# A change to a kernel

A Trainium2 kernel in Tile. Each change is traced through the code before it is run; then its result is given, and at the end why.

## The inputs

From the reference program:

~~~python
D_MODEL = 1024
BATCH = 1
SEQ = 256
DEPTH = 2
CTX_LEN = 256
GRID_W = 64
QBLK = 128
ROPE_BASE = 10000.0
NORM_EPS = 1e-6
NEG_INF = -1e30
SWA_HEADS = 8
SWA_KV_HEADS = 2
SWA_HEAD_DIM = 64
SWA_WINDOW = 128
MLA_HEADS = 8
MLA_Q_RANK = 256
MLA_KV_RANK = 128
MLA_NOPE_DIM = 64
MLA_ROPE_DIM = 32
MLA_V_DIM = 64
DIFF_HEADS = 8
DIFF_HEAD_DIM = 64
DIFF_EPS = 1e-5
N_GROUPS = 4
EXPERTS_PER_GROUP = 8
N_EXPERTS = N_GROUPS * EXPERTS_PER_GROUP
TOP_K = 2
EXPERT_FF = 512
MOE_BLK = 128
AB_IN_WIDTHS = (SWA_HEADS * SWA_HEAD_DIM, SWA_KV_HEADS * SWA_HEAD_DIM, SWA_KV_HEADS * SWA_HEAD_DIM, MLA_Q_RANK, MLA_KV_RANK, MLA_ROPE_DIM)
AB_IN_WIDTH = 512 + 128 + 128 + 256 + 128 + 32
AB_OUT_WIDTH = SWA_HEADS * SWA_HEAD_DIM + MLA_HEADS * MLA_V_DIM
DIFF_IN_WIDTHS = (DIFF_HEADS * 2 * DIFF_HEAD_DIM, DIFF_HEADS * 2 * DIFF_HEAD_DIM, DIFF_HEADS * 2 * DIFF_HEAD_DIM)
DIFF_IN_WIDTH = 3 * DIFF_HEADS * 2 * DIFF_HEAD_DIM
DIFF_OUT_WIDTH = DIFF_HEADS * 2 * DIFF_HEAD_DIM
~~~

The reference program's inputs, by name, type and shape:

~~~text
x: float32 [1, 256, 1024]
c: float32 [1, 1024]
ctx: float32 [1, 256, 1024]
c_ctx: float32 [1024]
norm_mix: float32 [2, 1024]
norm_ffn: float32 [2, 1024]
ada_w: float32 [2, 1024, 6144]
ada_b: float32 [2, 6144]
ab_w_in: float32 [1, 1024, 1184]
mla_q_norm: float32 [1, 256]
mla_w_uq: float32 [1, 256, 768]
mla_kv_norm: float32 [1, 128]
mla_w_ukv: float32 [1, 128, 1024]
swa_sink: float32 [1, 8]
ab_w_out: float32 [1, 1024, 1024]
diff_w_in: float32 [1, 1024, 3072]
diff_lambda_q1: float32 [1, 64]
diff_lambda_k1: float32 [1, 64]
diff_lambda_q2: float32 [1, 64]
diff_lambda_k2: float32 [1, 64]
diff_subln: float32 [1, 128]
diff_w_out: float32 [1, 1024, 1024]
router_group_w: float32 [2, 1024, 4]
router_group_b: float32 [2, 4]
router_expert_w: float32 [2, 1024, 32]
router_expert_b: float32 [2, 32]
expert_w1: float32 [2, 32, 1024, 512]
expert_w3: float32 [2, 32, 1024, 512]
expert_w2: float32 [2, 32, 512, 1024]
final_norm: float32 [1024]
~~~

## The kernel

This version passes the check below. Parts that the changes do not touch are left out, as marked.

~~~python
import math
from contextlib import ExitStack
import numpy as np
import concourse.bass as bass
import concourse.tile as tile
from concourse import mybir
from concourse._compat import with_exitstack
F32 = mybir.dt.float32
F32R = mybir.dt.float32r
BF = mybir.dt.bfloat16
I32 = mybir.dt.int32
AF = mybir.ActivationFunctionType
ALU = mybir.AluOpType
AX = mybir.AxisListType
E = mybir.EngineType
P = 128
D = 1024
KC = 8
SEQ = 256
NTOK = 512
NE = 32
EPS = 1e-6
DEPS = 1e-5
MLA_SCALE = 96.0 ** -0.5
LAMBDA_INIT = 0.8 - 0.6 * math.exp(-0.3)
SM = {}
# ... lines 27 to 32 left out
NSM = _o
CN = {}
# ... lines 35 to 39 left out
NCN = _o
NS = 24
ADL = 3
DWO = (4, 5, 6, 8, 0, 7, 9, 1, 10, 2, 11, 3)
ADO = {0: (0, 1), 1: (2, 3, 4), 2: (5,), 3: (6,), 4: (7,)}
NFIX = (4, 4)
# ... lines 46 to 51 left out
    tiles = []
# ... lines 53 to 59 left out
TILES = [_tiles(4, (128,) + (96,) * 3 + (64,) * 7, "EBACEBCDBCE"), _tiles(4, (96,) + (64,) * 6, "ECEBECECE")]
NTS = [len(ts) for ts in TILES]
COLS = [[rw_ for t in ts for rw_ in t] for ts in TILES]
assert all(all(sum(w for _, w in t) == P for t in ts) for ts in TILES)
assert all(sorted(r for r, _ in c) == list(range(NE)) for c in COLS)
def _segs(tiles):
    res, c = [], 0
    for t in tiles:
        o, s = 0, []
        for _, w in t:
            s.append((c, o, w))
            c, o = c + 1, o + w
        res.append(s)
    return res
SEGS = [_segs(ts) for ts in TILES]
GROUPS = [[[0]] + [list(range(i, min(i + 2, n))) for i in range(1, n, 2)] for n in NTS]
class Buf:
    def __init__(self, tile_, shape, dt):
        self.t = tile_
        n = int(np.prod(shape))
        v = tile_[:, 0:n]
        if dt is not F32:
            v = v.bitcast(dt)
        if len(shape) == 2:
            v = v.rearrange("p (a b) -> p a b", a=shape[0])
        elif len(shape) == 3:
            v = v.rearrange("p (a b c) -> p a b c", a=shape[0], b=shape[1])
        self.v = v
@with_exitstack
def model_kernel(ctx: ExitStack, tc: tile.TileContext, xin, small, cst, ada0, adaw, win, wuq, wukv, wout0, dwin,
                 wout1, ew, out):
    nc = tc.nc
    PE, ACT, DVE, GP, SP = nc.tensor, nc.scalar, nc.vector, nc.gpsimd, nc.sync
    PSUM = bass.MemoryType.PSUM
    cp = ctx.enter_context(tc.tile_pool(name="cp", bufs=1))
    sp = ctx.enter_context(tc.tile_pool(name="sp", bufs=NS))
    up = ctx.enter_context(tc.tile_pool(name="up", bufs=9))
    tp = ctx.enter_context(tc.tile_pool(name="tp", bufs=6))
    psa = ctx.enter_context(tc.tile_pool(name="psa", bufs=4, space=PSUM))
    psb = ctx.enter_context(tc.tile_pool(name="psb", bufs=3, space=PSUM))
    psc = ctx.enter_context(tc.tile_pool(name="psc", bufs=1, space=PSUM))
# ... lines 101 to 104 left out
    def S(shape, dt=F32, kind="data"):
        st_[kind] += 1
        assert st_["data"] + st_["w"] <= NS, st_
        return Buf(sp.tile([P, 2048], F32, tag="s", name="s"), shape, dt)
    def free(n):
        st_["data"] -= n
    def freew(n):
        st_["w"] -= n
        pump()
    def budget(n):
        st_["budget"] = n
        pump()
    def plan(key, src, part=None):
        order[key] = len(stream)
        stream.append((key, src, part))
    def emit():
        key, src, part = stream[st_["next"]]
        assert not limits or st_["next"] < limits[0], key
        st_["next"] += 1
        if part != 1:
            ready[key] = S((2048,), kind="w").t
        b = ready[key]
        src = src() if callable(src) else src
        if part is not None:
            src, b = (x[:, part * 1024:(part + 1) * 1024] for x in (src, b))
        dst = b[:, 0:src.shape[1]] if len(src.shape) == 2 else b.rearrange("p (a n) -> p a n", a=src.shape[1])
        SP.dma_start(out=dst, in_=src)
    def pump():
        end = limits[0] if limits else len(stream)
        while st_["next"] < end:
            least = beyond[1] if beyond and st_["next"] >= beyond[0] else 0
            if stream[st_["next"]][2] != 1 and st_["w"] >= NS - max(st_["budget"], st_["data"], least):
                break
            emit()
    def use(key):
        while st_["next"] <= order[key]:
            emit()
        return ready.pop(key)
    def U(shape=(512,), dt=F32):
        return up.tile([P] + list(shape), dt, tag="u", name="u")
    def T(shape=(8,), dt=F32):
        return tp.tile([P] + list(shape), dt, tag="t", name="t")
    def psA():
        return psa.tile([P, 512], F32, tag="A", name="psA")
    def psB():
        return psb.tile([P, 512], F32, tag="B", name="psB")
    def psC():
        return psc.tile([P, 512], F32, tag="C", name="psC")
    sm = cp.tile([P, NSM - P], F32, name="sm")
    cs = {}
    def smv(n):
        return sm[:, SM[n][0]:SM[n][1]]
    def csv(n):
        return cs[0][:, CN[n][0]:CN[n][1]]
    def plan_moe(l):
        def src(c, i):
            if c < NFIX[l]:
                return ew[l, c, i]
            def f():
                if (l, c) not in eregs:
                    eregs[l, c] = nc.values_load(eid_i[0:1, c:c + 1], engines=[E.SP], min_val=0, max_val=NE - 1)
                return ew[l, bass.ds(eregs[l, c], 1), i].rearrange("a p n -> (a p) n")
            return f
# ... lines 168 to 175 left out
    def plan_ada(l, part, ks=range(KC)):
        for k in ks:
            plan(("ada", l, part, k), adaw[l, k * P:(k + 1) * P, part * 2048:(part + 1) * 2048])
    def plan_mod(md):
        for k in range(4):
            plan(("ada", 1, -md, k), adaw[1, 2 * k * P:2 * (k + 1) * P, md * D:(md + 1) * D]
                 .rearrange("(a p) n -> p a n", p=P))
# ... lines 183 to 215 left out
    for _ in range(6):
        emit()
    identR = cp.tile([P, P], F32R, name="identR")
    ident = identR.bitcast(F32)
    iota1 = smv("iota")
    eid_i = cp.tile([P, NE], I32, name="eid_i")
    cnE = cp.tile([P, 2, NE], F32, name="cnE")
    ones2 = cp.tile([P, 2], F32, name="ones2")
    DVE.memset(ones2, 1.0 / D)
    ones1 = cp.tile([P, 1], F32, name="ones1")
    DVE.memset(ones1, 1.0)
    onesM = ones1.to_broadcast([P, P])
    epst = cp.tile([P, 2], F32, name="epst")
# ... lines 229 to 232 left out
    UB = cp.tile([P, P], BF, name="UB")
    onesB = cp.tile([P, P], BF, name="onesB")
    DVE.memset(onesB, 1.0)
    zerosB = cp.tile([P, 76], BF, name="zerosB")
    DVE.memset(zerosB, 0.0)
    negsink = cp.tile([P, 8], F32, name="negsink")
    desc = cp.tile([P, 8], F32, name="desc")
    DVE.tensor_copy(identR, idt)
    sc2 = T((KC, 2))
    scS = cp.tile([P, KC, 32], F32, name="scS")
    ACT.activation(sc2.rearrange("p k s -> p (k s)"), smv("cT"), AF.Silu)
    DVE.tensor_copy(scS.rearrange("p k (s r) -> p k s r", s=2), sc2[:, :, :, None].to_broadcast([P, KC, 2, 16]))
    modT = cp.tile([P, 2, 6, KC, 2], F32, name="modT")
    Amod = cp.tile([P, 2, 2, KC, 2], F32, name="Amod")
# ... lines 247 to 263 left out
    def ada_a(c):
        w = use(("ada0", c)).rearrange("p (k n) -> p k n", k=KC)
        ps = psC()
        for k in range(KC):
            j = 32 * (k % 4)
            PE.matmul(ps[j:j + 32, 0:256], scS[:, k, :], w[:, k, :], start=(k < 4), stop=(k >= 4))
        freew(1)
        ev = U((256,))
        ACT.copy(ev, ps[:, 0:256])
        return ev
    def ada_b(c, ev):
        ps = psB()
        for m in range(2):
            PE.transpose(ps[:, m * P:(m + 1) * P], ev[:, m * P:(m + 1) * P], ident)
        md = modT[:, 0, 0:2, c, :]
        DVE.tensor_reduce(out=md, in_=ps[:, 0:256].rearrange("p (m j s r) -> p m s j r", m=2, j=4, s=2)[:, :, :, :, 0],
                          axis=AX.X, op=ALU.add)
        DVE.tensor_tensor(md, md, adab[:, 0, 0:2, c:c + 1].to_broadcast([P, 2, 2]), ALU.add)
        DVE.scalar_tensor_tensor(out=Amod[:, 0, 0, c, :], in0=modT[:, 0, 1, c, :], scalar=1.0,
                                 in1=gT[:, 0, c:c + 1].to_broadcast([P, 2]), op0=ALU.add, op1=ALU.mult)
# ... lines 284 to 302 left out
    fillq = [(0, 1, k) for k in range(KC)] + [(0, 2, k) for k in range(KC)] + [(1, 0, k) for k in range(ADL)]
    def fill(n=1):
        for _ in range(n):
            if 1 in ada_ps:
                ada_end()
            if fillq:
                ada_step(*fillq.pop(0))
    def fill_all():
        fill(len(fillq) + 1)
    HALF = (slice(0, SEQ), slice(SEQ, NTOK))
    def split(hi, lo, src, eng=DVE, first=None):
        if first is None:
            ACT.copy(hi, src)
        else:
            first.tensor_copy(hi, src)
        eng.tensor_tensor(lo, src, hi.bitcast(F32), ALU.subtract)
    def mm3(ps, n, lhs, rhs):
        for k in range(n):
            lh, ll = lhs(k)
            rh, rl = rhs(k)
            PE.matmul(ps, lh, rh, start=(k == 0), stop=False)
            PE.matmul(ps, lh, rl, start=False, stop=False)
            PE.matmul(ps, ll, rh, start=False, stop=(k == n - 1))
    class Splits:
        def __init__(self, specs):
            self.specs, self.made, self.i, self.j = specs, [], 0, 0
# ... lines 329 to 350 left out
        def make(self):
            n = self.i
            while self.i == n and n < len(self.specs):
                self.step()
        def get(self, more=True):
            if not self.made:
                self.make()
            r = self.made.pop(0)
            if more:
                self.make()
            return r
    def proj_step(pss, ws2, k, rhs, n):
        for j in range(len(pss)):
            s = slice((j % 2) * P, (j % 2 + 1) * P)
            wh, wl = (x[:, k, s] for x in ws2[j // 2])
            rh, rl = rhs(k)
            o = pss[j][:, 0:n]
            PE.matmul(o, wh, rh, start=(k == 0), stop=False)
            PE.matmul(o, wh, rl, start=False, stop=False)
            PE.matmul(o, wl, rh, start=False, stop=(k == KC - 1))
    xT = [S((4, NTOK)), S((4, NTOK))]
    xmap = {c: xT[c // 4].v[:, c % 4, :] for c in range(KC)}
    def xc(c):
        return xmap[c]
    rstd0 = cp.tile([P, 4], F32, name="rstd0")
# ... lines 376 to 383 left out
    def xtrans(t, h):
        ps = psB()
        for q in range(4):
            PE.transpose(ps[:, q * P:(q + 1) * P], xtok[t // 2].v[:, t % 2, (4 * h + q) * P:(4 * h + q + 1) * P], ident)
        DVE.tensor_copy(xT[h].v[:, :, t * P:(t + 1) * P], ps.rearrange("p (q n) -> p q n", q=4))
# ... lines 389 to 393 left out
    dg = U((4, P))
# ... lines 395 to 400 left out
    free(2)
    def h_mul(l, c, pr):
        xa = U()
        for s in range(2):
            DVE.scalar_tensor_tensor(out=xa[:, HALF[s]], in0=xc(c)[:, HALF[s]], scalar=Amod[:, l, 0, c, s:s + 1],
                                     in1=pr[s], op0=ALU.mult, op1=ALU.mult)
        return xa
    def h_hi(l, c, xa, hi):
        for s in range(2):
            ACT.activation(hi[:, HALF[s]], xa[:, HALF[s]], AF.Identity, bias=modT[:, l, 0, c, s:s + 1])
    def h_lo(l, c, xa, hi, lo, gp=False):
        for s in range(2):
            hs, b = HALF[s], modT[:, l, 0, c, s:s + 1]
            if s and gp:
                GP.tensor_scalar(xa[:, hs], xa[:, hs], b, None, op0=ALU.add)
                GP.tensor_tensor(lo[:, hs], xa[:, hs], hi[:, hs].bitcast(F32), ALU.subtract)
            else:
                DVE.scalar_tensor_tensor(out=lo[:, hs], in0=xa[:, hs], scalar=b, in1=hi[:, hs].bitcast(F32),
                                         op0=ALU.add, op1=ALU.subtract)
# ... lines 420 to 429 left out
    def kr_step(c, pk):
        for j in range(4):
            PE.matmul(pk[32 * j:32 * j + 32, :], krw[:, c + j, :], xas.pop(c + j), start=(c == 0), stop=(c == 4))
# ... lines 433 to 462 left out
    DVE.tensor_copy(UB, csv("U"))
    def rope_lat(ps, dst, p0, cosn, sinn):
        t = U((SEQ,))
        r = U((SEQ,))
        DVE.tensor_tensor(t[p0:P], ps[p0:P, 0:SEQ], csv(cosn)[p0:P], ALU.mult)
        for q in range(p0 // 32, 4):
            a, b = slice(32 * q, 32 * q + 32), slice(32 * (q ^ 1), 32 * (q ^ 1) + 32)
            DVE.tensor_tensor(r[b], ps[a, 0:SEQ], csv(sinn)[a], ALU.mult)
        DVE.tensor_tensor(dst[p0:P, 0:SEQ], t[p0:P], r[p0:P], ALU.add)
    Y = S((4, NTOK))
    def proj(ws, j):
        ps = psB()
        s = slice(j * P, (j + 1) * P)
        mm3(ps, KC, lambda k: (ws[0][:, k, s], ws[1][:, k, s]), hc3)
        return ps
# ... lines 478 to 486 left out
    X = S((4, NTOK), F32R)
    Z = S((4, NTOK), F32R)
# ... lines 489 to 491 left out
    def latent_sums(n, qs):
        if not pqs:
            pqs.append(psA())
        for t in range(4):
            for i, q in enumerate(qs):
                PE.matmul(pqs[0][:, n + 2 * t:n + 2 * t + 2], q[:, t * P:(t + 1) * P], ones2, start=(i == 0),
                          stop=(i == len(qs) - 1))
    def latent_stats():
        pq = pqs[0]
        rqv = T((2, 4))
        for n, m in ((0, D / 256), (1, D / 128)):
            ACT.activation(rqv[:, n, :], pq[:, 8 * n:8 * n + 8].rearrange("p (t r) -> p t r", r=2)[:, :, 0], AF.Sqrt,
                           bias=epst[:, 0:1], scale=m)
        ACT.activation(T((1,)), epst[:, 0:1], AF.Exp)
        DVE.reciprocal(rqv, rqv)
        for n in range(2):
            dgs.append(U((4, P)))
            DVE.tensor_tensor(dgs[n], ident[:, None, :].to_broadcast([P, 4, P]),
                              rqv[:, n, :, None].to_broadcast([P, 4, P]), ALU.mult)
    def latents():
        pr = [psA(), psA()]
        for n in range(2):
            PE.matmul(pr[n], onesM, dgs[n].rearrange("p t n -> p (t n)"), start=True, stop=True)
        for j in range(2):
            DVE.scalar_tensor_tensor(out=Y.v[:, j, :], in0=Y.v[:, j, :], scalar=smv("qn")[:, j:j + 1], in1=pr[0],
                                     op0=ALU.mult, op1=ALU.mult)
            split(X.v[:, j, :], X.v[:, 2 + j, :], Y.v[:, j, :])
        DVE.scalar_tensor_tensor(out=Y.v[:, 2, :], in0=Y.v[:, 2, :], scalar=smv("kvn"), in1=pr[1], op0=ALU.mult,
                                 op1=ALU.mult)
        split(kvn3[0], kvn3[1], Y.v[:, 2, :])
    krb, krs = T((2,)), U()
    def kr_shift():
        pb = psB()
        for c in range(KC):
            j = 32 * (c % 4)
            PE.matmul(pb[j:j + 32, 0:2], krw[:, c, :], modT[:, 0, 0, c, :], start=(c < 4), stop=(c >= 4))
        DVE.tensor_copy(krb, pb[:, 0:2])
        for s in range(2):
            ACT.activation(krs[:, HALF[s]], pk[:, HALF[s]], AF.Identity, bias=krb[:, s:s + 1])
    def rope32(ps, ps2, dst):
        ACT.copy(dst[:, SEQ:], ps[:, SEQ:])
        t = U((2, SEQ))
        DVE.tensor_tensor(t[:, 0, :], ps[:, 0:SEQ], csv("cosB"), ALU.mult)
        DVE.tensor_tensor(t[:, 1, :], ps2[:, 0:SEQ], csv("sinB"), ALU.mult)
        DVE.tensor_tensor(dst[:, 0:SEQ], t[:, 0, :], t[:, 1, :], ALU.add)
    def kr_sum():
        ps, ps2 = psB(), psA()
        PE.matmul(ps, csv("sel"), krs, start=True, stop=True)
        PE.matmul(ps2[:, 0:SEQ], csv("sel2"), krs[:, 0:SEQ], start=True, stop=True)
        rope32(ps, ps2, Y.v[:, 3, :])
    kvn3 = [Z.v[:, n, :] for n in (0, 3)]
    lates, nlate = [], [0]
    def late(*a):
        lates.append(a)
        if len(lates) > 1:
            nlate[0] += 1
            split(*lates.pop(0), DVE if nlate[0] in (99,) else GP)
# ... lines 549 to 641 left out
    def unit_pv(u, PT):
# ... lines 643 to 660 left out
        DVE.tensor_tensor(lo[:, w], ps[:, 0:nq * P], hi[:, w].bitcast(F32), ALU.subtract)
    def run_units(units, scores, maxs, exps, scale, transpose, pv, fills, hook, prime=0, ex=None):
        n = len(units)
        mx, pts, PT = {}, {}, {}
# ... lines 665 to 735 left out
    def av_turn():
        ps = psB()
        for t in range(4):
            PE.transpose(ps[:, t * P:(t + 1) * P], avt[:, t * P:(t + 1) * P], ident)
        ACT.copy(Y.v[:, 0, :], ps)
    ex0 = {}
    def first(i):
        u = units[i]
        ex0[i] = unit_exp(u, *unit_max(u, unit_scores(u)))
    def hl_out(ps, hi, lo):
        ACT.copy(hi, ps)
        DVE.tensor_tensor(lo, ps, hi.bitcast(F32), ALU.subtract)
    def up_q(ps, blk, n):
        s = slice(blk * P, (blk + 1) * P)
        mm3(ps[:, 0:n], 2, lambda k: (wq[0][:, k, s], wq[1][:, k, s]),
            lambda k: (X.v[:, k, 0:n], X.v[:, 2 + k, 0:n]))
# ... lines 752 to 780 left out
    def early0(i):
        if i == 7:
            oT.append([S((KC, SEQ), F32R) for _ in range(2)])
        if i == 13:
            free(5)
            budget(17)
        if i in (15, 17, 19, 21):
            Wo.step(GP)
# ... lines 789 to 792 left out
    def stat_acc(acc, c, s):
        if c == 0:
            ACT.activation(acc, xc(c)[:, HALF[s]], AF.Square)
        else:
            sq = U((SEQ,))
            ACT.activation(sq, xc(c)[:, HALF[s]], AF.Square)
            DVE.tensor_tensor(acc, acc, sq, ALU.add)
    def rstd_tok(sq, bank=None):
        ps = (bank or psB)()
        PE.matmul(ps[:, 0:4], onesB, zerosB[:, 0:4], start=True, stop=False)
        for i, q in enumerate(sq):
            for t in range(2):
                PE.matmul(ps[:, 2 * t:2 * t + 2], q[:, t * P:(t + 1) * P], ones2, start=False,
                          stop=(i == len(sq) - 1 and t == 1))
        sd = T((4,))
        ACT.activation(sd[:, 0:2], ps[:, 0:4].rearrange("p (t r) -> p t r", r=2)[:, :, 0], AF.Sqrt,
                       bias=epst[:, 0:1])
        DVE.reciprocal(sd[:, 2:4], sd[:, 0:2])
        return sd[:, 2:4]
    def rstd_diag(rs):
        dg = U((2, P))
        for t in range(2):
            ACT.activation(dg[:, t, :], ident, AF.Copy, scale=rs[:, t:t + 1])
        return dg
    def rstd_spread(dg):
        ps = psB()
        for t in range(2):
            PE.matmul(ps[:, t * P:(t + 1) * P], onesM, dg[:, t, :], start=True, stop=True)
        return ps[:, 0:SEQ]
    def out_block(l, ws, c, s, oc, dst=None):
        ps = psA()
        n = slice((c % 2) * P, (c % 2 + 1) * P)
        mm3(ps[:, 0:SEQ], KC, lambda k: (ws[0][:, k, n], ws[1][:, k, n]), lambda k: oc(k, s))
        DVE.scalar_tensor_tensor(out=xc(c)[:, HALF[s]] if dst is None else dst, in0=ps[:, 0:SEQ],
                                 scalar=modT[:, l, 2, c, s:s + 1], in1=xc(c)[:, HALF[s]], op0=ALU.mult, op1=ALU.add)
    rw = smv("rw").rearrange("p (l k n) -> p l k n", l=2, k=KC)
    rb = smv("rb").rearrange("p (l n) -> p l n", l=2)
    PG = cp.tile([P, 4, 2 * NE], F32, name="PG")
    posm = cp.tile([P, 4, NE], F32, name="posm")
    Ghl = cp.tile([P, 4, NE, 2], F32R, name="Ghl")
    cnts = cp.tile([P, NE], F32, name="cnts")
    ev = cp.tile([P, 5, NE], F32, name="ev")
    ab = cp.tile([P, 4, NE], BF, name="ab")
    it = cp.tile([P, 4], F32, name="it")
    ii = cp.tile([P, 2], I32, name="ii")
    TT, RD = DVE.tensor_tensor, DVE.tensor_reduce
    d4 = desc[:, None, 0:4].to_broadcast([P, 2, 4])
    hi_t, lo_t = {}, {}
    rbias = cp.tile([P, 2, 36], F32, name="rbias")
    class Half:
        def __init__(self, l, s, ps, last=True):
            self.l, self.s, self.ps, self.last = l, s, None, last
            self.bank = ps
            self.rwa = U((KC, 36))
            rwb = U((KC, 36))
            TT(self.rwa, rw[:, l, :, :], Amod[:, l, 1, :, s:s + 1].to_broadcast([P, KC, 36]), ALU.mult)
            TT(rwb, rw[:, l, :, :], modT[:, l, 3, :, s:s + 1].to_broadcast([P, KC, 36]), ALU.mult)
            self.rwb = rwb
            self.sq = []
            self.xt, self.brow, self.xas = [], [], {}
        def squares(self, c):
            sq = U((SEQ,))
            ACT.activation(sq, xc(c)[:, HALF[self.s]], AF.Square)
            if c % 2 == 0:
                xa = U((2, SEQ))
                self.xas[c], self.xas[c + 1] = xa[:, 0, :], xa[:, 1, :]
            ACT.activation(self.xas[c], xc(c)[:, HALF[self.s]], AF.Copy,
                           scale=Amod[:, self.l, 1, c, self.s:self.s + 1])
            if 0 < c < 7:
                GP.tensor_tensor(self.sq[0], self.sq[0], sq, ALU.add)
            else:
                self.sq.append(sq)
        def products(self, c):
# ... lines 866 to 873 left out
            if c == 0:
                PE.matmul(ps[:, 0:76], onesB, zerosB, start=True, stop=False)
            if c in (2, 3):
                pb = psB()
                for q in range(4):
                    k = 4 * (c - 2) + q
                    PE.transpose(pb[:, q * P:(q + 1) * P],
                                 modT[:, self.l, 3, k, self.s:self.s + 1].to_broadcast([P, P]), ident)
                self.brow.append(U())
                ACT.copy(self.brow[-1], pb)
            if c == KC - 1:
                self.sums(0, 1)
            for t in range(2):
                PE.matmul(ps[:, 36 * t:36 * t + 36], xc(c)[:, HALF[self.s]][:, t * P:(t + 1) * P], self.rwa[:, c, :],
                          start=False, stop=False)
            if c == KC - 1:
                self.sums(1, 2)
            if c in (4, KC - 1):
                k0 = 0 if c == 4 else 4
                self.xt += [psB(), psB() if c == 4 else psA()]
                for t in range(2):
                    for q in range(4):
                        PE.matmul(self.xt[k0 // 2 + t][:, q * P:(q + 1) * P], self.xas[k0 + q][:, t * P:(t + 1) * P],
                                  ident, start=(q == 0 or not self.last), stop=not self.last, is_transpose=True)
        def sums(self, a, b):
            for i in range(a, b):
                for t in range(2):
                    PE.matmul(self.ps[:, 72 + 2 * t:74 + 2 * t], self.sq[i][:, t * P:(t + 1) * P], ones2,
                              start=False, stop=(i == 1 and t == 1))
    def ffn_in(h, torder):
        l, s, ps = h.l, h.s, h.ps
        t0 = 2 * s
        sd = T((4,))
        ACT.activation(sd[:, 0:2], ps[:, 72:76].rearrange("p (t r) -> p t r", r=2)[:, :, 0], AF.Sqrt,
                       bias=epst[:, 0:1])
        DVE.reciprocal(sd[:, 2:4], sd[:, 0:2])
        rs = sd[:, 2:4]
        rt = U((2, 256))
        lg = rt[:, :, 200:236]
        for t in range(2):
            DVE.scalar_tensor_tensor(out=lg[:, t, :], in0=ps[:, 36 * t:36 * t + 36], scalar=rs[:, t:t + 1],
                                     in1=rbias[:, s, :], op0=ALU.mult, op1=ALU.add)
        hi_t[s], lo_t[s] = S((2, D), F32R), S((2, D), F32R)
        cols = (slice(0, 512), slice(512, D))
        hs = {}
        def h_hi(t, q):
            ACT.copy(hi_t[s].v[:, t, cols[q]], hs[t, q])
        def h_lo(t, q, eng):
            eng.tensor_tensor(lo_t[s].v[:, t, cols[q]], hs[t, q], hi_t[s].v[:, t, cols[q]].bitcast(F32), ALU.subtract)
        last = t0 + 1 == torder[-1]
        def ps_lo(t, q):
            DVE.scalar_tensor_tensor(out=lo_t[s].v[:, t, cols[q]], in0=h.xt[2 * q + t], scalar=rs[:, t:t + 1],
                                     in1=hi_t[s].v[:, t, cols[q]].bitcast(F32), op0=ALU.mult, op1=ALU.subtract)
        if last:
            dg = U((2, P))
            for t in range(2):
                ACT.activation(dg[:, t, :], ident, AF.Copy, scale=sd[:, t:t + 1])
            for q in (1, 0):
                for t in range(2):
                    PE.matmul(h.xt[2 * q + t], dg[:, t, :], h.brow[q], start=False, stop=True)
            for q in (1, 0):
                for t in range(2):
                    ACT.activation(hi_t[s].v[:, t, cols[q]], h.xt[2 * q + t], AF.Copy, scale=rs[:, t:t + 1])
        else:
            for t in range(2):
                hs[t, 1] = U()
                ACT.activation(hs[t, 1], h.xt[2 + t], AF.Copy, scale=rs[:, t:t + 1])
                GP.tensor_tensor(hs[t, 1], hs[t, 1], h.brow[1], ALU.add)
            for t in range(2):
                h_hi(t, 1)
                h_lo(t, 1, GP)
        yield
        R = lambda a, n: rt[:, :, a:a + n]
        G = lambda a: rt[:, :, a:a + 32].rearrange("p t (g e) -> p t g e", g=4)
        g = lg[:, :, 0:4]
        e4 = lg[:, :, 4:36].rearrange("p t (g e) -> p t g e", g=4)
        gmax, t1, ps_, gs, gt1, gt2, pm1, pm2 = (R(n, 1) for n in range(8))
        ohg, eqg, m4, t4 = R(12, 4), R(16, 4), R(20, 4), R(24, 4)
        tq, oh1, oh2, px, pe = (G(n) for n in (28, 60, 92, 124, 160))
        gx = R(156, 4)
        b4 = lambda a: a.to_broadcast([P, 2, 4])
        b8 = lambda a: a[:, :, :, None].to_broadcast([P, 2, 4, 8])
        d84 = desc[:, None, None, :].to_broadcast([P, 2, 4, 8])
        RD(out=m4, in_=e4, axis=AX.X, op=ALU.max)
        RD(out=gmax, in_=g, axis=AX.X, op=ALU.max)
        TT(tq, e4, b8(m4), ALU.is_equal)
        TT(eqg, g, b4(gmax), ALU.is_equal)
        TT(tq, tq, d84, ALU.mult)
        TT(eqg, eqg, d4, ALU.mult)
        RD(out=t4, in_=tq, axis=AX.X, op=ALU.max)
# ... lines 964 to 975 left out
        TT(ab[:, t0:t0 + 2, :].rearrange("p t (g e) -> p t g e", g=4), oh1, oh2, ALU.add)
        if last:
            ps_lo(0, 1)
        for t in range(0 if last else 2):
            hs[t, 0] = U()
            DVE.scalar_tensor_tensor(out=hs[t, 0], in0=h.xt[t], scalar=rs[:, t:t + 1], in1=h.brow[0], op0=ALU.mult,
                                     op1=ALU.add)
            h_hi(t, 0)
            h_lo(t, 0, DVE)
        yield
        pp = (psA if last else psB)()[:, 0:128].rearrange("p (t n) -> p t n", t=4)
        for t in range(2):
            before = torder[:torder.index(t0 + t)]
            for i, b in enumerate(before):
                PE.matmul(pp[:, t, :], onesB, ab[:, b, :], start=(i == 0), stop=False)
            PE.matmul(pp[:, t, :], UB, ab[:, t0 + t, :], start=not before, stop=True)
        if last:
            for i, b in enumerate(torder):
                PE.matmul(pp[:, 2, :], onesB, ab[:, b, :], start=(i == 0), stop=(i == len(torder) - 1))
        DVE.scalar_tensor_tensor(out=PG[:, t0:t0 + 2, 0:NE], in0=pp[:, 0:2, :], scalar=1.0, in1=ab[:, t0:t0 + 2, :],
                                 op0=ALU.add, op1=ALU.mult)
        if last:
            DVE.tensor_copy(cnts, pp[:, 2, :])
        if t0 == torder[0]:
            ohS[0] = S((2, 1024), F32R)
        group_oh(l, 0, len(torder), PG, slice(t0, t0 + 2))
        if last:
            for t, q in ((0, 0), (1, 0), (1, 1)):
                ps_lo(t, q)
# ... lines 1005 to 1018 left out
        for pm, gt in ((pm1, gt1), (pm2, gt2)):
            TT(gt, gs, pm, ALU.mult)
            TT(gt, gt, ps_, ALU.mult)
        b32 = lambda a: a.to_broadcast([P, 2, 32])
        TT(R(60, 32), R(60, 32), b32(gt1), ALU.mult)
        TT(R(92, 32), R(92, 32), b32(gt2), ALU.mult)
        TT(PG[:, t0:t0 + 2, NE:], R(60, 32), R(92, 32), ALU.add)
    byl = lambda n, l: smv(n).rearrange("p (l c) -> p l c", l=2)[:, l, :]
    def rank(l):
# ... lines 1028 to 1032 left out
        DVE.scalar_tensor_tensor(out=key, in0=cnts[0:64], scalar=32.0, in1=byl("tie", l)[0:64], op0=ALU.mult, op1=ALU.add)
        TT(tmp, key, ident[0:64, 0:NE], ALU.mult)
        TT(tm2, key, ident[0:64, NE:64], ALU.mult)
        TT(tmp, tmp, tm2, ALU.add)
        RD(out=kc, in_=tmp, axis=AX.X, op=ALU.add)
# ... lines 1038 to 1046 left out
    def rank_ids():
        ps = psB()
        for i, v in enumerate((smv("pidx")[0:32], perm_[1][0:32])):
            PE.matmul(ps[:, i * NE:(i + 1) * NE], v.to_broadcast([32, P]), perm_[0][0:32, 0:NE], start=True, stop=True)
        DVE.tensor_copy(eid_i[0:1], ps[0:1, 0:NE])
        DVE.tensor_copy(cnE, ps[:, 0:2 * NE].rearrange("p (a n) -> p a n", a=2))
        limits.pop(0)
        pump()
    def permute_t(T_):
        ps = psB()
        for t in range(T_):
            PE.transpose(ps[0:64, t * P:(t + 1) * P], PG[:, t, :], ident)
        pt = U()
        ACT.copy(pt[0:64, 0:T_ * P], ps[0:64, 0:T_ * P])
        return pt
    def permute(T_, pt):
        ps = psB()
        for t in range(T_):
            PE.matmul(ps[:, t * 64:(t + 1) * 64], pt[0:64, t * P:(t + 1) * P], perm_[0][0:64, :], start=True,
                      stop=True)
        v = ps[:, 0:T_ * 64].rearrange("p (t n) -> p t n", t=T_)
        DVE.tensor_copy(posm[:, 0:T_, :], v[:, :, 0:NE])
        DVE.tensor_copy(Ghl[:, 0:T_, :, 0], v[:, :, NE:])
        TT(Ghl[:, 0:T_, :, 1], v[:, :, NE:], Ghl[:, 0:T_, :, 0].bitcast(F32), ALU.subtract)
    nb, cum, sel, w1_, w2_ = (ev[:, n, :] for n in range(5))
    def block_of(l):
        c0, ex, bs = (it[:, n:n + 1] for n in range(3))
        DVE.tensor_scalar(w1_, cum, -1.0, c0, op0=ALU.mult, op1=ALU.add)
        TT(w2_, w1_, nb, ALU.is_lt)
        DVE.scalar_tensor_tensor(out=sel, in0=w1_, scalar=0.0, in1=w2_, op0=ALU.is_ge, op1=ALU.mult)
        TT(w2_, sel, cnE[:, 0, :], ALU.mult)
        RD(out=ex, in_=w2_, axis=AX.X, op=ALU.add)
        DVE.tensor_copy(ii[:, 1:2], ex)
        DVE.scalar_tensor_tensor(out=w1_, in0=w1_, scalar=64.0, in1=byl("cap", l), op0=ALU.mult, op1=ALU.add)
        TT(w2_, sel, w1_, ALU.mult)
        RD(out=bs, in_=w2_, axis=AX.X, op=ALU.add)
        DVE.tensor_scalar(c0, c0, 1.0, None, op0=ALU.add)
# ... lines 1084 to 1097 left out
    def oh_of(g, T_):
        return ohS[0].v[:, g % 2, 0:T_ * 256].rearrange("p (t n) -> p t n", t=T_)
    def group_oh(l, g, T_, pos, ts=slice(0, 4)):
# ... lines 1101 to 1103 left out
        for i, n in enumerate(GROUPS[l][g]):
            segs = SEGS[l][n]
            while segs:
                c, o, w = segs[0]
                k = len([1 for x in segs if x[2] == w])
                dst = oh[:, :, i * P + o:i * P + o + k * w].rearrange("p t (a s) -> p t a s", a=k)
                TT(dst, iota1[:, None, None, 0:w].to_broadcast([P, n_t, k, w]),
                   pos[:, :, c:c + k][:, :, :, None].to_broadcast([P, n_t, k, w]), ALU.is_equal)
                segs = segs[k:]
    hi_c = lambda t, c: hi_t[t // 2].v[:, t % 2, c]
    lo_c = lambda t, c: lo_t[t // 2].v[:, t % 2, c]
    def gather0(T_, ts, pss, done=0):
        oh = oh_of(0, T_)
        for n, a in enumerate((hi_c, lo_c)):
            for hf in range(2):
                for i, t in enumerate(ts, done + n * len(ts)):
                    PE.matmul(pss[hf], oh[:, t, 0:P], a(t, slice(hf * 512, (hf + 1) * 512)), start=(i == 0),
                              stop=(i == 2 * T_ - 1))
    def moe(l, T_, gens, pre=None, hook=None, begin=None, end=None):
        nt = T_ * P
        nh = nt // SEQ
        cs_ = lambda c: slice(c * P, (c + 1) * P)
        def group_gather(g):
            xg = S((KC, 256))
            oh = oh_of(g, T_)
            n = P * len(GROUPS[l][g])
            if n == P:
                xts = []
                pss = pre if g == 0 and pre else [psA(), psA()]
                if g == 0:
                    gather0(T_, (0, 1), pss, 4 if pre else 0)
                for hf in range(2):
                    ps = pss[hf]
                    if g:
                        for t in range(T_):
                            for a, src in enumerate((hi_c, lo_c)):
                                PE.matmul(ps, oh[:, t, 0:n], src(t, slice(hf * 512, (hf + 1) * 512)),
                                          start=(t == 0 and a == 0), stop=(t == T_ - 1 and a == 1))
                    xts.append(U())
                    ACT.copy(xts[hf], ps)
                for hf in range(2):
                    ps = psB()
                    for q in range(4):
                        PE.transpose(ps[:, cs_(q)], xts[hf][:, cs_(q)], ident)
                    ACT.copy(xg.v[:, 4 * hf:4 * hf + 4, 0:n], ps.rearrange("p (c n) -> p c n", c=4))
                return xg
            for c0 in range(0, KC, 2):
                ps = psB()
                for i in range(2):
                    for t in range(T_):
                        for a, src in enumerate((hi_c, lo_c)):
                            PE.matmul(ps[:, i * n:(i + 1) * n], src(t, cs_(c0 + i)), oh[:, t, 0:n],
                                      start=(t == 0 and a == 0), stop=(t == T_ - 1 and a == 1))
                ACT.copy(xg.v[:, c0:c0 + 2, 0:n], ps[:, 0:2 * n].rearrange("p (c n) -> p c n", c=2))
            return xg
        def loader(e, wts):
            def f(m, hf):
                key = ("ew", l, e, 2 * m + hf)
                if key not in wts:
                    wts[key] = use(key)
                return wts[key].rearrange("p (k n) -> p k n", k=4)
            return f
        def ffn1(ps, parts, m, xg, ns, mid=None):
            for hf in range(2):
                for k in range(4):
                    for sl, wt in parts:
                        PE.matmul(ps[sl, :], xg(hf * 4 + k, sl), wt(m, hf)[:, k, :], start=(hf == 0 and k == 0),
                                  stop=(hf == 1 and k == 3))
                freew(ns)
                if mid and hf == 0:
                    mid()
        def hmid_of(hm, p1, p3, sl=None):
            sl = U() if sl is None else sl
            n = p1.shape[-1]
            ACT.activation(sl[:, 0:n], p1, AF.Silu)
            DVE.tensor_tensor(hm, sl[:, 0:n], p3, ALU.mult)
        def slots_t(oh, oht=None):
            ps = psB()
            for t in range(T_):
                PE.transpose(ps[:, t * P:(t + 1) * P].bitcast(F32R), oh[:, t, :], identR)
            oht = U((512,), F32R) if oht is None else oht
            ACT.copy(oht[:, 0:nt], ps[:, 0:nt])
            return oht
        def hmid_t(hm, ht=None):
            ps = psB()
            for q in range(4):
                PE.transpose(ps[:, q * P:(q + 1) * P], hm[:, q * P:(q + 1) * P], ident)
            ht = U() if ht is None else ht
            ACT.copy(ht, ps)
            return ht.rearrange("p (q s) -> p q s", q=4)
        def ffn2(ps, parts, hf, ht):
            for k in range(4):
                for sl, wt in parts:
                    PE.matmul(ps[sl, :], ht[:, k, sl], wt(2, hf)[:, k, :], start=(k == 0), stop=(k == 3))
        def y_split(ps, gsl, ysp=None):
            yh, yl = ysp or (U((512,), F32R), U((512,), F32R))
            ACT.activation(yh, ps, AF.Copy, scale=gsl)
            DVE.scalar_tensor_tensor(out=yl, in0=ps, scalar=gsl, in1=yh.bitcast(F32), op0=ALU.mult, op1=ALU.subtract)
            return yh, yl
        def add_to_x(c, ps):
            for s in range(nh):
                DVE.scalar_tensor_tensor(out=xc(c)[:, HALF[s]], in0=ps[:, HALF[s]], scalar=modT[:, l, 5, c, s:s + 1],
                                         in1=xc(c)[:, HALF[s]], op0=ALU.mult, op1=ALU.add)
        def combine(hf, ysp, oht, qs=range(4)):
            for q in qs:
                ps = psB()
                for a in range(2):
                    PE.matmul(ps[:, 0:nt], ysp[a][:, cs_(q)], oht[:, 0:nt], start=(a == 0), stop=(a == 1))
                add_to_x(hf * 4 + q, ps)
        def rest():
# ... lines 1214 to 1217 left out
            rf = S((4, 512)).v
            tmp, xt, xg, hb = (rf[:, n, :] for n in range(4))
            wt = lambda m, hf: wb[hf].t.rearrange("p (k n) -> p k n", k=4)
            hm, ht = hb[:, 0:256], hb[:, 256:512]
            with tc.If(nblk > 0):
                with tc.For_i(0, nblk, 1):
                    er = nc.values_load(ii[0:1, 1:2], engines=[E.SP], min_val=0, max_val=NE - 1)
                    def load(m):
                        for i in range(2):
                            SP.dma_start(out=wb[i].t,
                                         in_=ew[l, bass.ds(er, 1), 2 * m + i].rearrange("a p n -> (a p) n"))
                    load(0)
                    selb = sel[:, None, :].to_broadcast([P, T_, NE])
                    big = tmp[:, 0:4 * NE].rearrange("p (t e) -> p t e", t=4)
                    pb = T((4,))
# ... lines 1233 to 1235 left out
                    TT(oh.rearrange("p t (d s) -> p t d s", d=2),
                       iota1[:, None, None, 0:64].to_broadcast([P, T_, 2, 64]),
                       pb[:, 0:T_, None, None].to_broadcast([P, T_, 2, 64]), ALU.is_equal)
                    gg = T((4, 2), F32R)
                    for a in range(2):
# ... lines 1241 to 1300 left out
        NT = NTS[l]
        for p in range(NT):
# ... lines 1303 to 1320 left out
            for m in range(2):
                pm.append(psA())
                ffn1(pm[m], parts, m, xgc, len(segs), rank_ids if p == m == 0 else None)
                if m == 0:
# ... lines 1325 to 1359 left out
            for hf in range(2):
                if p == NT - 1 and hf:
                    end(0, lambda: combine(0, ys[0], oht))
                py = psA()
                ffn2(py, parts, hf, ht)
                freew(len(segs))
# ... lines 1366 to 1377 left out
    wss = []
    def out_half(l, s, h, oc, gen=None):
        for c in range(KC):
            if c % 2 == 0 and len(wss) <= c // 2:
                wss.append(Wo.get())
            out_block(l, wss[c // 2], c, s, oc)
            h.squares(c)
            if not gen and c == 2:
                ACT.activation(T((1,)), epst[:, 0:1], AF.Sqrt)
            if gen and c in (0, 1, 2, 5):
                next(gen, None)
            if c:
                h.products(c - 1)
            if c % 2 and gen:
                free(2)
                budget((12,11,9,8)[c // 2])
        h.products(KC - 1)
    half = Half(0, 1, psA, False)
    out_half(0, 1, half, och)
    gen = ffn_in(half, [2, 3, 0, 1])
    free(2)
    budget(14)
    half = Half(0, 0, psA)
    out_half(0, 0, half, och, gen)
    free(2)
    budget(8)
    last = ffn_in(half, [2, 3, 0, 1])
    next(last)
    pre = [psA(), psA()]
    gather0(4, (2, 3), pre)
    for _ in range(2):
        next(last)
    fillq.extend([(1, 0, k) for k in range(ADL, KC)])
    fill(3)
    next(last)
    fill(KC - ADL - 3)
    W1 = Splits([(("dwin", j), KC, 2) for j in DWO])
    sqs = [[], []]
    def squares(c):
        for s in range(2):
            sq = U((SEQ,))
            ACT.activation(sq, xc(c)[:, HALF[s]], AF.Square)
            if 0 < c < 5:
                GP.tensor_tensor(sqs[s][0], sqs[s][0], sq, ALU.add)
            elif c > 5:
                DVE.tensor_tensor(sqs[s][1], sqs[s][1], sq, ALU.add)
            else:
                sqs[s].append(sq)
    def end0(hf, add):
        if hf == 0:
            ACT.activation(T((1,)), epst[:, 0:1], AF.Sqrt)
        add()
        for c in range(4 * hf, 4 * hf + 4):
            squares(c)
    moe(0, 4, (last, gen), pre, fill_all, None, end0)
    fillq.extend([(1, 1, k) for k in range(KC)] + [(1, -4, k) for k in range(4)])
    cs[0] = U()
    SP.dma_start(out=cs[0], in_=cst[:, 0:512])
    fill(2)
    lamt = T((4,))
    lp = T((2,))
    lv = smv("lam").rearrange("p (a b) -> p a b", a=2)
    DVE.tensor_tensor(lp, lv[:, :, 0], lv[:, :, 1], ALU.mult)
    nlam = cp.tile([P, 1], F32, name="nlam")
    sl1 = cp.tile([P, 1], F32, name="sl1")
    DVE.tensor_scalar(sl1, smv("subln"), 1.0 - LAMBDA_INIT, None, op0=ALU.mult)
# ... lines 1444 to 1446 left out
    W1.step(DVE, DVE)
    rss = [rstd_tok(a, psA) for a in sqs]
    dgs = [rstd_diag(r) for r in rss]
    fill(1)
    prs = [rstd_spread(dg) for dg in dgs]
    for c in range(KC):
        xa = h_mul(1, c, prs)
# ... lines 1454 to 1458 left out
        xb = xa
    h_lo(1, KC - 1, xb, *h13(KC - 1), True)
    fill(2)
    ps = psB()
    PE.matmul(ps[:, 0:2], onesM, lp, start=True, stop=True)
    ACT.activation(lamt[:, 0:2], ps[:, 0:2], AF.Exp)
    DVE.tensor_tensor(lamt[:, 2:3], lamt[:, 1:2], lamt[:, 0:1], ALU.subtract)
    DVE.tensor_scalar(nlam, lamt[:, 2:3], -LAMBDA_INIT, None, op0=ALU.add)
    k1 = [[S((4, NTOK), F32R) for _ in range(2)] for _ in range(2)]
    def k_out(j, ps):
        dst = U()
        ACT.copy(dst[:, SEQ:], ps[:, SEQ:])
        rope_lat(ps, dst, 0, "cosA", "sinA")
        split(*(x[j // 4].v[:, j % 4, :] for x in k1), dst, GP)
    def k_tile(j2):
        ws = W1.get()
        for j in range(2):
            ps = psB()
            s = slice(j * P, (j + 1) * P)
            mm3(ps, KC, lambda k: (ws[0][:, k, s], ws[1][:, k, s]), h13)
            k_out(2 * j2 + j, ps)
        free(2)
    def q_tile(j2):
        ws = W1.get()
        for j in range(2):
            ps = psB()
            s = slice(j * P, (j + 1) * P)
            mm3(ps[:, 0:SEQ], KC, lambda k: (ws[0][:, k, s], ws[1][:, k, s]),
                lambda k: tuple(x[:, 0:SEQ] for x in h13(k)))
            dst = U((SEQ,))
            rope_lat(ps, dst, 0, "cosA", "sinA")
            split(*(x.v[:, 2 * j2 + j, :] for x in q1), dst, GP)
        free(2)
    def v_tile(j):
        ws = W1.get()
        for t2 in range(2):
            ps = psB()
            for t in range(2):
                ts_ = slice((2 * t2 + t) * P, (2 * t2 + t + 1) * P)
                mm3(ps[:, t * 256:(t + 1) * 256], KC, lambda k: tuple(x[:, ts_] for x in h13(k)),
                    lambda k: (ws[0][:, k, :], ws[1][:, k, :]))
            ACT.copy(v1[j // 2].v[:, 2 * t2:2 * t2 + 2, (j % 2) * 256:(j % 2 + 1) * 256],
                     ps.rearrange("p (t n) -> p t n", t=2))
        free(2)
    wl = [W1.get(False)]
    pss = [psA() for _ in range(2)]
    for k in range(KC):
        proj_step(pss, wl, k, h13, NTOK)
# ... lines 1507 to 1518 left out
    def d_scores(u):
        h, qt = u
        ps = [psA(), psA()]
        for a, b in ((0, 0), (0, 1), (1, 0)):
            for i in range(2):
                pr = slice(64 * i, 64 * i + 64)
                PE.matmul(ps[i], q1[a].v[pr, h, qt * P:(qt + 1) * P], k1[b][h // 4].v[pr, h % 4, :],
                          start=(a + b == 0), stop=(a == 1))
        return ps
    def d_max(u, ps):
        st = T((8,))
        for i in range(2):
            DVE.tensor_reduce(out=st[:, i:i + 1], in_=ps[i], axis=AX.X, op=ALU.max)
        DVE.tensor_scalar(st[:, 2:4], st[:, 0:2], -0.125, None, op0=ALU.mult)
        return ps, st
    def d_exp(u, ps, st):
        res = []
        for i in range(2):
            pt = U()
            ACT.activation(pt, ps[i], AF.Exp, bias=st[:, 2 + i:3 + i], scale=0.125, accum_out=st[:, 4 + i:5 + i])
            res.append(pt)
        return res, st
    def d_scale(u, res):
        pts, st = res
        DVE.reciprocal(st[:, 6:8], st[:, 4:6])
        DVE.scalar_tensor_tensor(out=st[:, 7:8], in0=st[:, 7:8], scalar=st[:, 4:5], in1=nlam, op0=ALU.mult,
                                 op1=ALU.mult)
        DVE.scalar_tensor_tensor(out=pts[0], in0=pts[1], scalar=st[:, 7:8], in1=pts[0], op0=ALU.mult, op1=ALU.add)
        return pts[0], st[:, 6:7]
    def d_transpose(u, pts):
        pt, rec = pts
        ps = psB()
        for b in range(4):
            PE.transpose(ps[:, b * P:(b + 1) * P], pt[:, b * P:(b + 1) * P], ident)
        o = U()
        ACT.copy(o, ps)
        return o, rec
    ssD = cp.tile([P, 2, 16], F32, name="ssD")
    def d_pv(u, PTs):
        h, qt = u
        PT, rec = PTs
        ps = psB()
        for b in range(4):
            PE.matmul(ps[:, 0:P], PT[:, b * P:(b + 1) * P], v1[h // 4].v[:, b, (h % 4) * P:(h % 4 + 1) * P],
                      start=(b == 0), stop=(b == 3))
        sq = U((P,))
        ACT.activation(sq, ps[:, 0:P], AF.Square, scale=rec, accum_out=ssD[:, 0, 2 * h + qt:2 * h + qt + 1])
        DVE.tensor_scalar(oD.v[:, 2 * h + qt, :], ps[:, 0:P], rec, None, op0=ALU.mult)
    Wo = Splits([(("wout1", j), KC, 2) for j in range(4)])
    oDs = []
    def d_rstd(a, b):
        ACT.activation(ssD[:, 1, a:b], ssD[:, 0, a:b], AF.Sqrt, bias=epst[:, 1:2], scale=1.0 / P)
        DVE.reciprocal(ssD[:, 1, a:b], ssD[:, 1, a:b])
    def d_norm(hp):
        v = oD.v[:, 4 * hp:4 * hp + 4, :]
        TT(v, v, ssD[:, 1, 4 * hp:4 * hp + 4][:, :, None].to_broadcast([P, 4, P]), ALU.mult)
    def d_turn(hp):
        ps = psB()
        for i in range(4):
            PE.transpose(ps[:, i * P:(i + 1) * P], oD.v[:, 4 * hp + i, :], ident)
        hi, lo = (x.v[:, 2 * hp:2 * hp + 2, :].rearrange("p a b -> p (a b)") for x in oDs)
        ACT.activation(hi, ps, AF.Copy, scale=sl1)
        DVE.scalar_tensor_tensor(out=lo, in0=ps, scalar=sl1, in1=hi.bitcast(F32), op0=ALU.mult, op1=ALU.subtract)
    def early1(i):
# ... lines 1583 to 1589 left out
        if i == 14:
            oDs.extend(S((KC, SEQ), F32R) for _ in range(2))
            d_rstd(0, 12)
        if i == 15:
# ... lines 1594 to 1597 left out
            d_norm(2)
            d_turn(1)
    run_units([(h, qt) for h in range(8) for qt in range(2)], d_scores, d_max, d_exp, d_scale, d_transpose, d_pv,
              lambda i: i in (1, 2, 3, 14, 15), early1, 3)
    d_rstd(12, 16)
    d_norm(3)
    d_turn(2)
    fill_all()
    free(5)
    budget(9)
    d_turn(3)
    free(1)
    x1 = S((KC, SEQ))
    half = Half(1, 0, psC)
    for c in range(KC):
        if c % 2 == 0:
            ws = Wo.get(False)
        out_block(1, ws, c, 0, lambda k, s: tuple(x.v[:, k, :] for x in oDs), x1.v[:, c, :])
        xmap[c] = x1.v[:, c, :]
        half.squares(c)
        if c:
            half.products(c - 1)
        if c % 2:
            free(2)
            Wo.make()
    half.products(KC - 1)
    free(4)
    budget(5)
    last = ffn_in(half, [0, 1])
    fillq.extend([(1, -5, k) for k in range(4)])
    for n in (0, 0, 4, 0):
        next(last)
        fill(n)
    fin = {}
    def begin1():
        fin["g"], fin["o"] = S((KC, P)), S((2, D))
        GP.tensor_tensor(fin["g"].v, ident[:, None, :].to_broadcast([P, KC, P]),
                         gT[:, 4, :, None].to_broadcast([P, KC, P]), ALU.mult)
    def end1(hf, add):
        if hf == 0:
            ACT.activation(T((1,)), epst[:, 0:1], AF.Sqrt)
            fin["ps"] = psC()
            PE.matmul(fin["ps"][:, 0:4], onesB, zerosB[:, 0:4], start=True, stop=False)
        add()
        fin[hf] = [psA(), psA()]
        for c in range(4 * hf, 4 * hf + 4):
            sq = U((SEQ,))
            ACT.activation(sq, xc(c)[:, 0:SEQ], AF.Square)
            for t in range(2):
                PE.matmul(fin[hf][t][:, (c % 4) * P:(c % 4 + 1) * P], xc(c)[:, t * P:(t + 1) * P], fin["g"].v[:, c, :],
                          start=True, stop=True)
            for t in range(2):
                PE.matmul(fin["ps"][:, 2 * t:2 * t + 2], sq[:, t * P:(t + 1) * P], ones2, start=False,
                          stop=(c == KC - 1 and t == 1))
    moe(1, 2, (last,), None, fill_all, begin1, end1)
    sd = T((4,))
    ACT.activation(sd[:, 0:2], fin["ps"][:, 0:4].rearrange("p (t r) -> p t r", r=2)[:, :, 0], AF.Sqrt,
                   bias=epst[:, 0:1])
    DVE.reciprocal(sd[:, 2:4], sd[:, 0:2])
    for hf in range(2):
        cols = slice(hf * 512, (hf + 1) * 512)
        for t in range(2):
            o = fin["o"].v[:, t, cols]
            if t:
                ACT.activation(o, fin[hf][t], AF.Copy, scale=sd[:, 2 + t:3 + t])
            else:
                DVE.tensor_scalar(o, fin[hf][t], sd[:, 2 + t:3 + t], None, op0=ALU.mult)
            SP.dma_start(out=out[t * P:(t + 1) * P, cols], in_=o)
def _rope_tables(n, dim):
    rows = n // 64
    row = np.repeat(np.arange(rows, dtype=np.float32), 64)
    col = np.tile(np.arange(64, dtype=np.float32), rows)
    nf = dim // 4
    inv = (np.float32(10000.0) ** (-np.arange(nf, dtype=np.float32) / np.float32(nf))).astype(np.float32)
    ang = np.concatenate([row[:, None] * inv, col[:, None] * inv], axis=-1).astype(np.float32)
    return np.cos(ang).astype(np.float32), np.sin(ang).astype(np.float32)
def _constants():
    cst = np.zeros((P, NCN), np.float32)
    def put(n, a):
        cst[:, CN[n][0]:CN[n][1]] = a
# ... lines 1678 to 1690 left out
def _layout(a):
# ... lines 1692 to 1695 left out
    def put(n, v):
        sm[:, SM[n][0]:SM[n][1]] = np.asarray(v).reshape(P, -1) if np.asarray(v).shape[0] == P else v
# ... lines 1698 to 1713 left out
    put("lam", lam)
    put("ident", np.eye(P, dtype=f))
    put("rkc", np.broadcast_to(np.array([[r for r, _ in c] for c in COLS], f).reshape(1, -1), (P, 64)))
    put("cap", np.broadcast_to(np.array([[w for _, w in c] for c in COLS], f).reshape(1, -1), (P, 64)))
# ... lines 1718 to 1721 left out
    put("tiec", np.tile(tie.T, (4, 1)))
    put("pidx", np.tile(np.arange(NE, dtype=f), 4).reshape(P, 1))
# ... lines 1724 to 1728 left out
    def kmaj(w):
        return w.reshape(-1, P, w.shape[1]).transpose(1, 0, 2).reshape(P, -1)
# ... lines 1731 to 1760 left out
_NAMES = ("xin", "small", "cst", "ada0", "adaw", "win", "wuq", "wukv", "wout0", "dwin", "wout1", "ew")
def kernel(**inputs):
    import concourse.bacc as bacc
    from concourse.bass_utils import run_bass_kernel_spmd
    arrays = _layout({k: np.asarray(v) for k, v in inputs.items()})
    nc = bacc.Bacc("TRN2", target_bir_lowering=False, num_devices=1, dynamic_dma_scratch_size=1024)
    args = [nc.dram_tensor(f"in_{n}_dram", arrays[n].shape, F32, kind="ExternalInput").ap() for n in _NAMES]
    o = nc.dram_tensor("out_0_dram", (SEQ, D), F32, kind="ExternalOutput").ap()
    with tile.TileContext(nc) as tc:
        model_kernel(tc, *args, o)
    r = run_bass_kernel_spmd(nc, [{f"in_{n}_dram": arrays[n] for n in _NAMES}], core_ids=[0])
    return r.results[0]["out_0_dram"].reshape(1, SEQ, D)
~~~

## The check

Each version is built for the chip and then run in the instruction-level simulator with its race detector on. The run must end, and the outputs must be finite and agree with the reference within bounds. A version can fail by a data race, a semaphore race, a deadlock, NaN or inf, wrong values, a read of memory that it has not written, or a refusal by the build. The simulator fills memory that was never written with NaN and refuses most reads of bytes that still belong to an earlier tile. Tile gives a tile its slot at its first write; tiles of one tag take their slots in the order in which the code first writes them, while other ready work may be reordered; a deadlock over slots is found when the kernel is built.

## Change 1, to the kernel above

~~~diff
--- before.py
+++ after.py
@@ -925,12 +925,15 @@
             DVE.scalar_tensor_tensor(out=lo_t[s].v[:, t, cols[q]], in0=h.xt[2 * q + t], scalar=rs[:, t:t + 1],
                                      in1=hi_t[s].v[:, t, cols[q]].bitcast(F32), op0=ALU.mult, op1=ALU.subtract)
         if last:
-            dg = U((2, P))
+            pr = psB()
             for t in range(2):
-                ACT.activation(dg[:, t, :], ident, AF.Copy, scale=sd[:, t:t + 1])
+                PE.matmul(pr[:, t * P:(t + 1) * P], sd[:, t:t + 1].to_broadcast([P, P]), ident, start=True, stop=True)
+            sdr = U((SEQ,))
+            ACT.activation(sdr, pr[:, 0:SEQ], AF.Copy, scale=1.0 / 32)
             for q in (1, 0):
                 for t in range(2):
-                    PE.matmul(h.xt[2 * q + t], dg[:, t, :], h.brow[q], start=False, stop=True)
+                    r = slice(64 * q + 32 * t, 64 * q + 32 * t + 32)
+                    PE.matmul(h.xt[2 * q + t], sdr[r, t * P:(t + 1) * P], h.brow[q][r], start=False, stop=True)
             for q in (1, 0):
                 for t in range(2):
                     ACT.activation(hi_t[s].v[:, t, cols[q]], h.xt[2 * q + t], AF.Copy, scale=rs[:, t:t + 1])
@@ -1132,6 +1135,7 @@
                 pss = pre if g == 0 and pre else [psA(), psA()]
                 if g == 0:
                     gather0(T_, (0, 1), pss, 4 if pre else 0)
+                    fill(2 if pre else 1)
                 for hf in range(2):
                     ps = pss[hf]
                     if g:
@@ -1405,12 +1409,10 @@
     next(last)
     pre = [psA(), psA()]
     gather0(4, (2, 3), pre)
-    for _ in range(2):
+    fillq.extend([(1, 0, k) for k in range(ADL, KC)])
+    for n in (0, 0, KC - ADL - 2):
         next(last)
-    fillq.extend([(1, 0, k) for k in range(ADL, KC)])
-    fill(3)
-    next(last)
-    fill(KC - ADL - 3)
+        fill(n)
     W1 = Splits([(("dwin", j), KC, 2) for j in DWO])
     sqs = [[], []]
     def squares(c):
@@ -1625,7 +1627,7 @@
     budget(5)
     last = ffn_in(half, [0, 1])
     fillq.extend([(1, -5, k) for k in range(4)])
-    for n in (0, 0, 4, 0):
+    for n in (0, 2, 0, 1):
         next(last)
         fill(n)
     fin = {}
~~~

### Trace

1. The diff, in order.
- Hunk 1, `ffn_in`, the `if last:` arm. `dg = U((2, P))` and its two ACT writes go. In come `pr = psB()` (tag "B", pool `psb`), two matmuls into `pr[:, 0:256]`, `sdr = U((SEQ,))` (tag "u") with one ACT copy scaled by 1/32, and four matmuls with K=32 on partitions `r` into `h.xt[2 * q + t]`.
- Hunk 2, `group_gather`: `fill(2 if pre else 1)` after `gather0` when g == 0.
- Hunk 3, the layer 0 driver: the `fillq.extend` moves ahead of the `next(last)` calls, and the fills become 0, 0, 3.
- Hunk 4, the layer 1 driver: the fills go from (0, 0, 4, 0) to (0, 2, 0, 1).

2. Hunk 1, the arithmetic. The stationary operand is `sd[:, t:t + 1].to_broadcast([P, P])` and the moving operand is `ident`. Since a matmul gives lhsT.T @ rhs, `pr[m, t*128+n]` = sum over k of sd[k,t]·I[k,n] = sd[n,t], the same on every row m. `sdr` is that over 32. The matmul with `sdr[r, t * P:(t + 1) * P]` (32 by 128) and `h.brow[q][r]` (32 by 512) gives sum over 32 rows of sd[m,t]/32 · brow[k,n]. Is `brow` the same on every row? It is the transpose of `modT[...].to_broadcast([P, P])`, so out[j,k] = mod[k] for each j. The sum is sd[m,t]·mod[n], which is what diag(sd) @ brow gave. 1/32 is a power of two. The values close.

3. Hunk 1, legality. For (q,t) = (0,0), (0,1), (1,0), (1,1), `r` starts at 0, 32, 64, 96, and both operands share it. The Trainium skill's TensorE page admits row tiles starting at 0/32/64/96. The four outputs are four different tiles, so four different banks, and different row tiles never meet in one bank. The earlier transposes into those banks use all 128 rows, so they share rows with every 32-row tile; they are not disjoint row tiles running side by side. A step-0 stationary operand is also what `onesM` is. `sd` is written by the ACT Sqrt above, under the same name. `sdr[r]` lies inside the 256 columns written by ACT. Nothing is found here.

4. Hunk 1, PSUM slots. The pools are `psa` bufs=4, `psb` bufs=3, `psc` bufs=1, eight banks in all, one per tile. Which "B" tiles are live when `pr` is first written? In `products`:
`self.xt += [psB(), psB() if c == 4 else psA()]`, run at c in (4, 7).
At c == 4, k0 = 0: `xt[0]` is psB and `xt[1]` is psB.
At c == 7, k0 = 4: `xt[2]` is psB and `xt[3]` is psA.
Three of the four `xt` tiles carry tag "B", which is every slot of `psb`. They are first written by `PE.matmul(self.xt[k0 // 2 + t]..., is_transpose=True)` inside `products`, ahead of `ffn_in` in code order. Their slots are therefore taken before `pr`'s first write.

5. When does a "B" slot come back? For the layer 0 second half, `half = Half(0, 0, psA)` and `torder` = [2, 3, 0, 1]: t0 = 0, t0 + 1 = 1 = torder[-1], so `last` is true. The accesses of `xt[0]` left after the transposes are:
- `PE.matmul(h.xt[2 * q + t], sdr[...], h.brow[q][r], start=False, stop=True)` with q=0, t=0;
- the ACT copy into `hi_t[s]`;
- `ps_lo(0, 0)`, after the third yield.
`xt[1]` has the like, with `ps_lo(1, 0)`. `xt[2]` has the matmul at q=1, t=0, its ACT copy, and `ps_lo(0, 1)` after the second yield. Each tile's release depends on all its accessors, and each chain begins with a matmul that reads `sdr`.

6. Can any of the three be released before `pr` is written? `sdr` is written only by `ACT.activation(sdr, pr[:, 0:SEQ], ...)`, which reads `pr`. `pr` is written by the two new matmuls, whose first needs a "B" slot. The chain is: `pr` needs a slot of `xt[0]`, `xt[1]` or `xt[2]`; that release needs the matmul on `sdr`; `sdr` needs `pr`. Every one of the three slots leads back to `pr`, so no reordering of ready work opens it. Tiles of one tag are first written in code order, so `pr` cannot slip in ahead of the transposes either.

7. Could the count be off because another tile name or pool is meant? `def psB()` allocates from `psb` with `tag="B"`, and `psb` has bufs=3. The kernel's own fourth stage takes `pp = (psA if last else psB)()`, so there too a last half avoids tag "B". The removed `dg` came from the "u" pool and needed no bank, so before the change this arm wrote no new PSUM tile. Lines 866 to 873 of `products` are left out, but the printed lines already fill the pool; a further "B" tile there could only add to it. The cycle stands.

8. The first half, `Half(0, 1, psA, False)`: t0 = 2, t0 + 1 = 3 is not 1, so `last` is false and the arm is not run. The first meeting is therefore the layer 0 second half. The layer 1 half, `Half(1, 0, psC)` with torder [0, 1], also has `last` true and holds the same three "B" tiles, so it meets the same cycle.

9. Hunks 2 and 3. KC - ADL = 5 steps are queued. The old fills were 3 + 2; the new are 3 in the driver plus `fill(2)` in `group_gather` for layer 0, again 5. The weights are streamed in `plan` order, which does not change; the bodies of `ada_step` and `ada_end` are left out. No count disagrees.

10. Hunk 4. Four steps `(1, -5, k)`: old 4, new 2 + 1, then `fill(1)` in `group_gather` as `pre` is None, 4 in all. How `ada_step` takes its bank is in left-out lines, so nothing is rested on it.

11. Weighing. The values and operand positions of the new matmuls close. The slot cycle does not: three "B" slots are all held by `xt[0]`, `xt[1]` and `xt[2]`, and each release waits on `pr`, a fourth "B" tile. It holds on every schedule and is met when the build allocates slots. The forecast is a deadlock found by the build.

Verdict before the run: it deadlocks (chance of passing: 3 in 100).

### Result

The version deadlocked.

~~~text
DeadlockException: Deadlock detected!
Tile psB_3140 (needed by I-3141, InstMatmult from kernel.py::930) is waiting for a slot of tag 'B' of pool 'psb' (bufs=3); all of that tag's slots are held by psB_3036, psB_3037, psB_3122.
If the tiles on a line above must be live at the same time, raise bufs= for their tag or give some of them another tag.
  line 1771, in kernel: with tile.TileContext(nc) as tc:
~~~

## Trying a fix

Steps 4 to 6 found it: `psB_3140`, needed by I-3141 at line 930, is `pr`; `psB_3036`, `psB_3037`, `psB_3122` are `xt[0]`, `xt[1]`, `xt[2]`. Tag "A" must hold only `h.ps` and `xt[3]` beside it; tag "C" likely holds the half-filled ada sums.

~~~diff
--- before.py
+++ after.py
@@ -926,5 +926,5 @@
                                      in1=hi_t[s].v[:, t, cols[q]].bitcast(F32), op0=ALU.mult, op1=ALU.subtract)
         if last:
-            pr = psB()
+            pr = psA()
             for t in range(2):
                 PE.matmul(pr[:, t * P:(t + 1) * P], sd[:, t:t + 1].to_broadcast([P, P]), ident, start=True, stop=True)
~~~

In layer 0 `h.ps`, `xt[3]` and `pr` take three of four "A" slots; `pr` is released after `sdr` and `h.ps` after the logits, so `pre` and then `pp` find slots. Layer 1 holds fewer. The remaining risks are the 32-row matmuls' rounding beside expert selection and the moved fills, whose bodies are not printed, which the deadlock may have hidden. Chance of passing: 83 in 100.

The patched version passed the check.

The run confirms that the deadlock is gone and that all four hunks pass together; no run tested the moved fills alone, and the patched version was not run on a chip. The patch cures the fault and keeps the whole change, giving up only a spare "A" slot until `sdr` is written. That `h.ps` holds an "A" slot in layer 0, and that tag "C" holds ada sums, rest partly on left-out lines.

## Why change 1 failed

A tile waits until one of its tag's bufs slots is released, as the message shows; that a release follows all the tile's accessors is how Tile generates releases. If a tag is full and each tile that holds a slot of it has an accessor that depends on a new tile, the new tile can therefore not take that tag. Before the change `dg` came from the "u" pool, so this arm opened no new bank while the `xt` tiles were live.

On a chip. The build stops while the instructions are being ordered, so no program exists and nothing reaches a chip.

The trace in hindsight. The forecast was right. Steps 4 to 6 decided it, and they hold. Step 10 leaves the banks of `ada_step`, which are in left-out lines, open and says so; step 9 likewise leaves the bodies of `ada_step` and `ada_end` open, and step 7 notes the left-out part of `products`. The message settles step 7's doubt about name and pool. The patched version keeps the row-sliced matmuls, which supports step 3, and the fills of steps 9 and 10, for this check.

To carry over. When a change adds a tile between the first write and the last use of other tiles, count the live tiles of its tag against bufs, and where they fill the tag, see whether every one of their releases depends on the new tile.
